# A change to a kernel

A Trainium2 kernel in raw Bass. Each change is traced through the code before it is run; then its result is given, and at the end why.

## The inputs

From the reference program:

~~~python
D_MODEL = 1024
BATCH = 1
SEQ = 256
DEPTH = 2
N_MIXERS = 4
Q_BLOCK = 128
GATHER_CHUNK = 16
MAX_POS_OFFSET = 4096
MLA_HEADS = 8
MLA_NOPE = 128
MLA_ROPE = 64
MLA_V = 128
MLA_Q_RANK = 256
MLA_KV_RANK = 256
ROPE_BASE = 10000.0
MOBA_HEADS = 8
MOBA_HD = 128
MOBA_BLOCK = 256
MOBA_TOPK = 3
NSA_HEADS = 8
NSA_GROUPS = 2
NSA_HD = 128
NSA_CMP_LEN = 32
NSA_CMP_STRIDE = 16
NSA_SEL_BLOCK = 64
NSA_SEL_TOPN = 16
NSA_WINDOW = 512
NSA_FORCE_BONUS = 100.0
SB_HEADS = 8
SB_HD = 128
D_FF = 2816
CONV_W = 3
LN_EPS = 1e-5
RMS_EPS = 1e-6
NEG = -1e30
TINY = 1e-30
DEEPNORM_ALPHA = (2 * DEPTH) ** 0.25
DEEPNORM_BETA = (8 * DEPTH) ** -0.25
HEAD_DIM = 64
A_Q_HEADS = 8
A_KV_HEADS = 2
A_GROUP = A_Q_HEADS // A_KV_HEADS
WINDOW = 128
BLOCK = 128
B_HEADS = 8
A_WIDTH = A_Q_HEADS * HEAD_DIM
A_KV_WIDTH = A_KV_HEADS * HEAD_DIM
B_WIDTH = B_HEADS * HEAD_DIM
ATTN_WIDTH = A_WIDTH + B_WIDTH
ATTN_IN = sum(ATTN_SPLITS)
REL_BUCKETS = 32
REL_MAX_EXACT = 16
REL_MAX_DIST = 128
LRU_BLOCKS = 8
def setup_inputs(seed=0):
    out = dict(first_inputs(seed))
    for name, value in second_inputs(seed + 1).items():
        if name != "x":
            out[name + "_2"] = value
    return out
def setup_inputs(seed=0):
    import zlib
    import numpy as np
    out = dict(_drawn_inputs(seed))
    spreads = {}
    factors = {'ffn_conv_b': 8.0,
     'mla_q_norm': 8.0,
     'mla_kv_norm': 8.0,
     'rel_bias_2': 8.0,
     'norm_g_2': 7.186,
     'ada_b_2': 3.603,
     'attn_sinks_2': 64.0,
     'attn_b_f_2': 4.105,
     'lru_conv_b_2': 6.17,
     'lru_w_a_2': 3.219,
     'lru_b_a_2': 64.0,
     'lru_b_x_2': 33.728}
    for name, (base, spread) in spreads.items():
        noise = np.random.default_rng([zlib.crc32(name.encode()), seed]).standard_normal(out[name].shape)
        drawn = base * np.exp(spread * noise) if base else spread * noise
        out[name] = __import__('jax').numpy.asarray(drawn.astype(out[name].dtype))
    for name, factor in factors.items():
        out[name] = (out[name] * factor).astype(out[name].dtype)
    return out
~~~

## The kernel

This version passes the check below. Parts that the changes do not touch are left out, as marked.

~~~python
from contextlib import ExitStack
import numpy as np
import concourse.bass as bass
from concourse import mybir
P = 128
D = 1024
KT = D // P
S = 256
QB = S // P
DFF = 2816
FT = DFF // P
FI = FT // 2
HEADS = 8
NOPE, ROPE, VD = 128, 64, 128
MLA_RANK = 256
# ... lines 16 to 18 left out
ALPHA = 4.0 ** 0.25
LN_EPS, RMS_EPS = 1e-5, 1e-6
NEG = -1e30
CAUSAL = P + S
# ... lines 23 to 34 left out
RAW = 3
UNITS = 6
UL = 1024
AHEAD = UNITS - 1
# ... lines 39 to 44 stand in the diff
C_MASK = 5 * P
C_COL = C_MASK + CAUSAL
# ... lines 47 to 81 left out
    root = HD2 ** 0.5
# ... lines 83 to 90 left out
    def cols(key, src, n0, n=256, copies=1):
# ... lines 92 to 171 left out
def build(nc, w, consts, out):
# ... lines 173 to 180 left out
    def unit0(*key):
        return 2 * chunk_of[key]
    landed, count = [], [0] * RAW
# ... lines 184 to 188 left out
    mod_landed, count = [], [0] * MODRAW
# ... lines 190 to 195 left out
    with ExitStack() as ctx:
# ... lines 197 to 199 left out
        def sem(name):
            if name not in sems:
                sems[name] = ctx.enter_context(nc.semaphore(name))
            return sems[name]
# ... lines 204 to 212 left out
        grow = sb("grow", [P, D])
# ... lines 214 to 218 left out
        bias = sb("bias", [P, 8 * S])
# ... lines 220 to 229 left out
        small = sb("small", [P, 96])
        bf = sb("bf", [16, 1])
# ... lines 232 to 238 stand in the diff
        def grid(ap, n):
            return ap.rearrange("p (n s) -> p n s", n=n)
# ... lines 241 to 257 left out
        hf = kk[:, 4 * S:12 * S]
# ... lines 259 to 267 left out
        def xrows(t, h=None):
            return x[:, t * D:(t + 1) * D] if h is None else x[:, t * D + 512 * h:t * D + 512 * h + 512]
        def qrows(t, h):
            return qz[:, t * D + 512 * h:t * D + 512 * h + 512]
        gain_row = [bias[:, 4 * S:8 * S], bias[:, 4 * S:8 * S], vv[:, 0:D], vv[:, 0:D]]
        offset_row = [vv[:, 0:D], kk[:, 8 * S:12 * S], vv[:, D:2 * D], vv[:, D:2 * D]]
        final_row = kk[:, 8 * S:12 * S]
        last_unit = [unit0("mla_o", 3) + 1, unit0("ffo", 0, FI - 1) + 1, unit0("moba_o", 3) + 1,
# ... lines 276 to 291 stand in the diff
            for name, n in rows:
                pcol[name] = cols[:, at:at + n]
# ... lines 294 to 316 left out
        turn_of = {key: n for n, key in enumerate(turn_keys)}
# ... lines 318 to 321 left out
        def _(sp):
# ... lines 323 to 351 left out
            for t in range(2):
                for h in range(2):
                    sp.wait_ge(sem("out_rows"), 2 * t + h + 1)
                    sp.dma_start(out[0, t * P:(t + 1) * P, 512 * h:512 * h + 512], qrows(t, h)).then_inc(
# ... lines 356 to 359 left out
        def _(pool):
# ... lines 361 to 371 left out
            pool.dma_start(relb[0:BUCKETS, :], w["rel_bias_2"]).then_inc(sem("relb_in"), 16)
# ... lines 373 to 379 stand in the diff
                if h >= 2:
# ... lines 381 to 386 left out
            for h in range(2, HEADS):
                alibi_table(h)
                if h in (4, 7):
                    n = 7 * KT - 1 + (h - 4) // 3
                    modulation(n, n + 1)
            modulation(7 * KT + 1, 7 * KT + 2)
            pool.wait_ge(sem("head_out"), 16)
            pool.wait_ge(sem("x_updated"), 2)
# ... lines 395 to 403 stand in the diff
            modulation(8 * KT + VZ, len(mods))
# ... lines 405 to 410 left out
        def _(pe):
# ... lines 412 to 423 left out
            def columns_chunk(key, dst, a, width=256, e=None, heads=None):
                u0 = unit0(*key)
                step = min(width, P)
                for u in (u0, u0 + 1):
                    start_unit(u)
# ... lines 429 to 435 stand in the diff
                            at = k * width + f * step
                            ins = feature_product(dst[0:step, f * S:(f + 1) * S], u,
                                                  lambda r: r[:, at:at + step], tiles(a[0], kt, kt + 1),
                                                  tiles(a[1], kt, kt + 1), kt == 0 and f == 0, kt == KT - 1)
# ... lines 440 to 444 left out
            def turn(key):
                n = turn_of[key]
                if n >= 4:
                    pe.wait_ge(sem("turn_read"), n - 3)
                return bank[n % 4]
            def fold(g, b, parts=range(4)):
                pe.wait_ge(sem("mod_summed"), mod_end[g])
                for part in parts[:mod_width[g] // (4 * P)]:
                    n = fold_n[0]
                    if n >= 2:
                        pe.wait_ge(sem("fold_summed"), n - 1)
                    if part in row_parts.get(g, ()):
                        ins = pe.matmul(bank[b[n % 2]][:, :], ones[:, :], modacc[g][:, part * 512:part * 512 + 512],
                                        start=True, stop=True)
                    else:
                        for i in range(4):
                            at = (4 * part + i) * P
                            ins = pe.transpose(bank[b[n % 2]][:, i * P:(i + 1) * P], modacc[g][:, at:at + P], ident)
# ... lines 463 to 469 stand in the diff
                    for m in range(KT):
                        if m % 4 == 0:
                            if t and m == 0:
# ... lines 473 to 479 stand in the diff
            def attention(kind, scores, value, pair):
                h0 = HEAD[kind]
# ... lines 482 to 529 left out
            def out_projection(name, g=None, parts=range(4)):
                u0 = unit0(name, 0)
                ready = heads[name]
                for kt in range(KT - TAIL):
                    start_unit(u0 + kt)
                    pe.wait_ge(sem("o_ready"), ready[kt])
                    for t, h in ((0, 1), (1, 0), (0, 0), (1, 1)) if kt == 0 else BLOCKS:
                        if kt == 0 and name in ("mla_o", "moba_o") and t == h:
                            pe.wait_ge(sem("o_ready"), ready[6 + t])
                        ins = row_block(u0 + kt, (o_hi, o_lo), kt, t, h, kt == 0, False)
                    ins.then_inc(sem("w_used"), 1)
                if g is not None:
                    fold(g, (0, 1), parts)
                for kt in range(KT - TAIL, KT):
                    start_unit(u0 + kt)
                    pe.wait_ge(sem("o_ready"), ready[kt])
                for t, h in BLOCKS:
                    for kt in range(KT - TAIL, KT):
                        ins = row_block(u0 + kt, (o_hi, o_lo), kt, t, h, False, kt == KT - 1)
                        if (t, h) == BLOCKS[-1] and kt < KT - 1:
                            ins.then_inc(sem("w_used"), 1)
                    ins.then_inc(sem("w_used" if (t, h) == BLOCKS[-1] else "acc_done"), 1)
            def ffn(l):
                for i in range(FI + 1):
                    n = l * FI + i
                    if i < FI:
# ... lines 556 to 560 left out
                            pe.wait_ge(sem("ff_gated"), n)
# ... lines 562 to 569 stand in the diff
                        u0 = unit0("ffo", l, i - 1)
                        pe.wait_ge(sem("ff_g_ready"), n)
                        slot = lambda u: 2 * ((n - 1) % 2) + u - u0
                        if i < FI:
# ... lines 574 to 580 left out
                        else:
# ... lines 582 to 588 left out
                            row_block(unit0("ffo", l, FI - 2) + 1, (o_hi, o_lo), held, 1, 1, False, False).then_inc(sem("w_used"), 1)
                            row_block(u0, (o_hi, o_lo), slot(u0), 1, 1, False, False).then_inc(sem("w_used"), 1)
                            row_block(u0 + 1, (o_hi, o_lo), slot(u0 + 1), 1, 1, False, True).then_inc(sem("w_used"), 1)
# ... lines 592 to 618 left out
            pe.wait_ge(sem("fold_summed"), 4)
# ... lines 620 to 717 left out
            pe.wait_ge(sem("turn_read"), 12)
# ... lines 719 to 733 left out
            pe.wait_ge(sem("turn_read"), turn_of[("a_kv", 0)] + 1)
# ... lines 735 to 743 left out
            pe.wait_ge(sem("turn_read"), turn_of[("b_v", 1)] + 1)
# ... lines 745 to 752 left out
            attention("fgt",
                      lambda h: [(tiles(qz, 4 + h // 2, 5 + h // 2), tiles(kk, 4 + h, 5 + h)),
                                 (rstd[:, S:2 * S], tiles(bias, h, h + 1))],
                      lambda h, t: vtile(t, 4 + h), True)
            pe.wait_ge(sem("shifted"), 32)
# ... lines 758 to 764 stand in the diff
                end_chunk(columns_chunk(key, turn(key), (h_hi, h_lo), e=None if m else 5))
# ... lines 766 to 768 left out
            pe.wait_ge(sem("turn_read"), turn_of[("l_gate", LRU_EARLY - 1)] + 1)
            for i, name in enumerate(("w_a", "w_x")):
                u0 = unit0(name, 0)
# ... lines 772 to 788 left out
        def _(act):
            nxt = [0]
            def ahead(u):
                while nxt[0] <= min(u, NU - 1):
                    v = nxt[0]
                    if v % 2 == 0:
                        act.wait_ge(sem(f"w_in{v // 2 % RAW}"), landed[v // 2])
                    if v >= UNITS:
                        act.wait_ge(sem("w_used"), v - UNITS + 1)
                    act.activation(hi(v), raw_unit(v), ACT.Copy).then_inc(sem("w_hi_ready"), 1)
                    nxt[0] += 1
# ... lines 800 to 803 left out
            def h_high(e, m, src):
                act.activation(tiles(h_hi, m, m + 1), tiles(src, m, m + 1), ACT.Identity,
                               bias=lncol[:, 16 * e + 8 + m:16 * e + 9 + m],
                               scale=lncol[:, 16 * e + m:16 * e + m + 1]).then_inc(sem("h_hi_ready"), 1)
            def gate_bias(p):
                act.dma_start(grow[:, :], gate_row[p].broadcast_to([P, D])).then_inc(sem("grow_in"), 16)
            def ln_rows(n):
                act.dma_start(gain_row[n], w["ln_g"][n // 2, n % 2:n % 2 + 1, :].broadcast_to([P, D])).then_inc(
                    sem("rows_in"), 16)
                act.dma_start(offset_row[n], w["ln_b"][n // 2, n % 2:n % 2 + 1, :].broadcast_to([P, D])).then_inc(
# ... lines 814 to 833 stand in the diff
                    act.wait_ge(sem("h_evicted"), 8 * i + m + 1)
                    act.activation(tiles(h_hi, m, m + 1), tiles(hf, m, m + 1), ACT.Copy).then_inc(
                        sem("h_hi_act"), 1)
                act.wait_ge(sem("coefs"), e + 1)
# ... lines 838 to 877 stand in the diff
                h0 = HEAD[kind]
                ahead(first_unit + AHEAD)
                sc = SCALE[kind]
                for t in range(HEADS + 3):
                    if t < HEADS:
# ... lines 883 to 886 left out
                        act.activation(p[:, 0:P], p[:, 0:P], ACT.Exp, bias=st[:, 2:3], scale=sc,
                                       accum_out=st[:, 4:5]).then_inc(sem("exped"), 1)
                        act.activation(p[:, P:CAUSAL], p[:, P:CAUSAL], ACT.Exp, bias=st[:, 3:4], scale=sc,
                                       accum_out=st[:, 5:6]).then_inc(sem("exped"), 1)
                        if kind == "swa":
                            act.activation(st[:, 8:10], st[:, 2:4], ACT.Exp,
                                           bias=sinks[:, t:t + 1]).then_inc(sem("sink_ready"), 1)
                    if 1 <= t < HEADS + 1:
# ... lines 895 to 898 left out
                        act.activation(p[:, 0:P], p[:, 0:P], ACT.Copy, scale=st[:, 6:7]).then_inc(
                            sem("prob_part"), 1)
                        act.activation(p[:, P:CAUSAL], p[:, P:CAUSAL], ACT.Copy, scale=st[:, 7:8]).then_inc(
# ... lines 902 to 908 left out
                            act.wait_ge(sem("ebias_out"), 16)
# ... lines 910 to 922 left out
            def ffn(l):
                w2, cb = pcol[f"conv_w{l}"], pcol[f"conv_b{l}"]
                for i in range(FI):
                    n = l * FI + i
                    product("ffa", l, i)
                    for t in range(2):
                        f = 2 * i + t
                        s = 2 * (n % 2) + t
                        act.activation(tiles(conv, s, s + 1), bank[0][:, t * S:(t + 1) * S], ACT.Identity,
                                       bias=cb[:, f:f + 1], scale=w2[:, 2 * FT + f:2 * FT + f + 1]).then_inc(
# ... lines 933 to 937 left out
                    if i == FI - 1:
                        sqrt_table()
                    product("ffb", l, i)
# ... lines 941 to 947 stand in the diff
            act.wait_ge(sem("c_turned"), 1)
# ... lines 949 to 1037 left out
                    sem("turn_read"), 1)
                if i == 0:
                    act.wait_ge(sem("x_updated"), 1)
                    act.wait_ge(sem("h_ready"), 24)
# ... lines 1042 to 1045 left out
                act.activation(dst, grid(b[:, :], 2), ACT.Copy).then_inc(sem("turn_read"), 1)
# ... lines 1047 to 1056 left out
            act.activation(tiles(kk, 8, 10), b[:, :], ACT.Copy).then_inc(sem("turn_read"), 1)
            b = turned(("f", 0))
            act.wait_ge(sem("attn_in"), 16 * 3)
            act.activation(prob[0:16, 0:S], b[0:16, 0:S], ACT.Identity, bias=bf[:, :]).then_inc(sem("turn_read"), 1)
# ... lines 1061 to 1064 left out
                    act.activation(tiles(qz, at, at + 2), b[:, :], ACT.Copy).then_inc(sem("turn_read"), 1)
# ... lines 1066 to 1076 left out
                    sem("turn_read"), 1)
# ... lines 1078 to 1086 left out
                        last.then_inc(sem("turn_read" if o and t else "bv_part"), 1)
# ... lines 1088 to 1097 left out
                    sem("turn_read"), 1)
# ... lines 1099 to 1113 left out
                    act.wait_ge(sem("h_ready"), 48)
# ... lines 1115 to 1121 left out
                act.activation(prob[:, m * 512:(m + 1) * 512], b[:, :], ACT.Silu).then_inc(sem("turn_read"), 1)
# ... lines 1123 to 1146 left out
                act.activation(tiles(kk, 2 * m, 2 * m + 2), b[:, :], ACT.Silu).then_inc(sem("turn_read"), 1)
# ... lines 1148 to 1155 left out
        def _(dve):
            nxt, mod_n, fold_n, chain = [0], [0], [0], [0]
            def link(ins):
                chain[0] += 1
                ins.then_inc(sem("vec_step"), 1)
                dve.wait_ge(sem("vec_step"), chain[0])
            def magnitude(dst, src):
                return dve.scalar_tensor_tensor(dst, src, -1.0, src, ALU.mult, ALU.max)
            def ahead(u):
                while nxt[0] <= min(u, NU - 1):
                    v = nxt[0]
                    dve.wait_ge(sem("w_hi_ready"), v + 1)
                    dve.tensor_tensor(lo(v), raw_unit(v), hi(v).bitcast(F32), ALU.subtract).then_inc(
                        sem("w_lo_ready"), 1)
                    nxt[0] += 1
# ... lines 1171 to 1189 left out
                            dve.wait_ge(sem("fold_turned"), parts_before[last_sum[g] + 1])
# ... lines 1191 to 1196 left out
            def fold(g, b, parts=range(4)):
                width = mod_width[g] // (4 * P)
                rows = row_parts.get(g, ())
                for part in parts[:width]:
                    n = fold_n[0]
                    dve.wait_ge(sem("fold_turned"), n + 1)
                    src = bank[b[n % 2]][:, :]
                    if part in rows:
                        dve.wait_ge(sem("grow_in"), 16 * gate_of[g] + 16)
                        dst = grow[:, part % 2 * 512:part % 2 * 512 + 512]
                        dve.tensor_tensor(dst, src, dst, ALU.add).then_inc(sem("fold_summed"), 1)
                    else:
                        at = 16 * g + 4 * part
                        dve.tensor_reduce(modc[:, at:at + 4], src.rearrange("p (i c) -> p i c", i=4),
                                          AX.X, ALU.add).then_inc(sem("fold_summed"), 1)
                    fold_n[0] += 1
                own = [part for part in range(width) if part not in rows]
                if not own or own[-1] not in parts:
                    return
                dve.wait_ge(sem("fold_summed"), fold_n[0])
                name, r, n = fold_bias[g]
                at = 16 * g + 4 * own[0]
                link(dve.tensor_tensor(modc[:, at:at + n], modc[:, at:at + n], pcol[name][:, r:r + n], ALU.add))
            def mod8(g, half):
                return modc[:, 16 * g + 8 * half:16 * g + 8 * half + 8]
            def coefficients(e, shift, scale, gain=None, offset=None):
                cs, ct = lncol[:, 16 * e:16 * e + 8], lncol[:, 16 * e + 8:16 * e + 16]
                link(dve.tensor_scalar(cs, scale, 1.0, None, ALU.add))
                if offset is not None:
                    link(dve.tensor_tensor(ct, offset, cs, ALU.mult))
                    link(dve.tensor_tensor(ct, ct, shift, ALU.add))
                else:
                    link(dve.tensor_copy(ct, shift))
                if gain is not None:
                    link(dve.tensor_tensor(cs, cs, gain, ALU.mult))
                dve.nop().then_inc(sem("coefs"), 1)
            def h_full(e, m, src):
                dve.tensor_scalar(tiles(hf, m, m + 1), src, lncol[:, 16 * e + m:16 * e + m + 1],
                                  lncol[:, 16 * e + 8 + m:16 * e + 9 + m], ALU.mult, ALU.add).then_inc(
                                      sem("h_full"), 1)
            def h_low(e, m):
                dve.wait_ge(sem("h_full"), 8 * e + m + 1)
                dve.wait_ge(sem("h_hi_ready"), 8 * e + m + 1)
                dve.tensor_tensor(tiles(h_lo, m, m + 1), tiles(hf, m, m + 1),
                                  tiles(h_hi, m, m + 1).bitcast(F32), ALU.subtract).then_inc(sem("h_ready"), 1)
# ... lines 1242 to 1248 stand in the diff
                if b == 0:
                    dve.wait_ge(sem("fold_summed"), fold_n[0])
                if b < 3:
                    dve.wait_ge(sem("acc_done"), 3 * p + b + 1)
# ... lines 1253 to 1282 stand in the diff
                    else:
                        dve.wait_ge(sem("h_hi_act"), 4 * i + m // 2 + 1)
                    dve.tensor_tensor(tiles(h_lo, m, m + 1), tiles(hf, m, m + 1),
# ... lines 1286 to 1318 stand in the diff
                def finished(t):
                    for h in range(2):
                        dve.scalar_tensor_tensor(xrows(t, h), xrows(t, h), nst(t, N_R),
                                                 offset_row[3][:, 512 * h:512 * h + 512], ALU.mult,
# ... lines 1323 to 1346 stand in the diff
                ahead(first_unit + AHEAD)
                for t in range(HEADS + 4):
                    if t < HEADS:
# ... lines 1350 to 1369 left out
                        else:
                            dve.tensor_scalar(st[:, 2:4], st[:, 0:2], -SCALE[kind], None, ALU.mult).then_inc(
# ... lines 1372 to 1380 left out
                    if t >= 4 and not pair:
                        h = t - 4
                        dve.wait_ge(sem("o_hi_ready"), h0 + h + 1)
                        dve.tensor_tensor(tiles(o_lo, h, h + 1), bank[(4, 7)[h % 2]][:, 0:S],
                                          tiles(o_hi, h, h + 1).bitcast(F32), ALU.subtract).then_inc(
# ... lines 1386 to 1391 stand in the diff
                    n = l * FI + i
                    s = 2 * (n % 2)
                    product("ffa", l, i)
                    for t in range(2):
# ... lines 1396 to 1398 left out
                        dve.scalar_tensor_tensor(c[:, 1:S], a[:, 0:S - 1], w01[:, FT + f:FT + f + 1], c[:, 1:S],
                                                 ALU.mult, ALU.add).then_inc(sem("ff_tap"), 1)
                    for t in range(2):
# ... lines 1402 to 1404 left out
                        dve.scalar_tensor_tensor(c[:, 2:S], a[:, 0:S - 2], w01[:, f:f + 1], c[:, 2:S],
                                                 ALU.mult, ALU.add).then_inc(sem("ff_conv"), 1)
# ... lines 1407 to 1410 left out
                    dve.wait_ge(sem("ff_g_hi"), n + 1)
# ... lines 1412 to 1431 stand in the diff
                link(dve.reciprocal(a, a))
# ... lines 1433 to 1438 left out
            def angles(dst, quarter):
                link(dve.tensor_scalar(turns, angle, 1 / (2 * np.pi), quarter, ALU.mult, ALU.add))
                link(dve.tensor_scalar(turns, turns, MAGIC, None, ALU.add))
                link(dve.tensor_scalar(turns, turns, -MAGIC, None, ALU.add))
                src = angle
                for part in TURN:
                    link(dve.scalar_tensor_tensor(dst, turns, -part, src, ALU.mult, ALU.add))
# ... lines 1446 to 1451 stand in the diff
            dve.wait_ge(sem("pos_in"), 16 * 2)
# ... lines 1453 to 1497 left out
            for j in range(2):
# ... lines 1499 to 1505 left out
                dve.tensor_tensor(tiles(of, 2 * j, 2 * j + 2), tiles(kk, 8, 10), tiles(kk, 10, 12),
                                  ALU.add).then_inc(sem("q_rotated"), 1)
# ... lines 1508 to 1512 left out
            causal = lambda t: (mask[:, 0:P], mask[:, P:CAUSAL])
            for t, (a, b) in enumerate(((0, P), (P, CAUSAL))):
                link(dve.tensor_scalar(dist[:, a:b], pos[:, 0:b - a], posq[:, t:t + 1], None, ALU.subtract))
                link(magnitude(dist[:, a:b], dist[:, a:b]))
                dve.tensor_tensor(dist[:, a:b], dist[:, a:b], mask[:, a:b], ALU.subtract).then_inc(
# ... lines 1518 to 1530 left out
            for i in range(12):
# ... lines 1532 to 1539 stand in the diff
                      lambda t: (alibi[t % 2][:, 0:P], alibi[t % 2][:, P:CAUSAL]))
# ... lines 1541 to 1553 left out
            dve.wait_ge(sem("turn_read"), turn_of[("f", 0)] + 1)
# ... lines 1555 to 1582 left out
            link(dve.scalar_tensor_tensor(v, q, -2.0, v, ALU.mult, ALU.add))
            link(dve.tensor_tensor_scan(rstd[0:16, 0:S], ones[0:16, 0:1].broadcast_to([16, S]), v, 0.0, ALU.mult,
                                        ALU.add))
            dve.tensor_scalar(rstd[:, S:2 * S], rstd[:, 0:S], const(C_COL + 4), const(C_COL + 5), ALU.mult,
# ... lines 1587 to 1593 stand in the diff
            for h in range(HEADS):
                dve.tensor_scalar(tiles(bias, h, h + 1), rstd[:, 0:S], const(C_SELF + h), const(C_SEL1 + h),
# ... lines 1596 to 1602 stand in the diff
            link(dve.scalar_tensor_tensor(small[:, 80:88], small[:, 56:64], 2.0, small[:, 80:88], ALU.mult, ALU.add))
            link(dve.tensor_scalar(lam8, small[:, 80:88], -LRU_C, None, ALU.mult))
            def o_low(src, m, count):
                dve.wait_ge(sem("o_hi_ready"), count + m + 1)
                dve.tensor_tensor(tiles(o_lo, 2 * m, 2 * m + 2), tiles(src, 2 * m, 2 * m + 2),
                                  tiles(o_hi, 2 * m, 2 * m + 2).bitcast(F32), ALU.subtract).then_inc(
                                      sem("o_ready"), 1)
            for m in range(5):
                if m < 4:
                    product("a_gate", m)
                    dve.wait_ge(sem("turn_read"), turn_of[("a_gate", m)] + 1)
                    dve.wait_ge(sem("pair_read"), 8)
                    dve.tensor_tensor(tiles(of, 2 * m, 2 * m + 2), tiles(of, 2 * m, 2 * m + 2),
                                      prob[:, (m % 2) * 512:(m % 2 + 1) * 512], ALU.mult).then_inc(
# ... lines 1617 to 1630 stand in the diff
            low(5)
            cw = pcol["conv2_w"]
            def xc_low(m):
                dve.wait_ge(sem("xc_hi"), m + 1)
                dve.tensor_tensor(tiles(o_lo, 2 * m, 2 * m + 2), tiles(kk, 2 * m, 2 * m + 2),
                                  tiles(o_hi, 2 * m, 2 * m + 2).bitcast(F32), ALU.subtract).then_inc(
                                      sem("xc_ready"), 1)
            for m in range(4):
# ... lines 1639 to 1653 left out
                dve.nop().then_inc(sem("turn_read"), 1)
# ... lines 1655 to 1686 left out
                dve.wait_ge(sem("turn_read"), turn_of[("l_gate", m)] + 1)
# ... lines 1688 to 1721 left out
~~~

## The check

Each version is built for the chip and then run in the instruction-level simulator with its race detector on. The run must end, and the outputs must be finite and agree with the reference within bounds. A version can fail by a data race, a semaphore race, a deadlock, NaN or inf, wrong values, a read of memory that it has not written, or a refusal by the build. The simulator fills memory that was never written with NaN and refuses most reads of bytes that still belong to an earlier tile.

## Change 1, to the kernel above

~~~diff
--- before.py
+++ after.py
@@ -39,6 +39,7 @@
 MODRAW = 2
 LRU_EARLY = 1
 SD = 3
+SKEW = 8
 TAIL = 3
 VZ = 10
 C_ID, C_SWAP32, C_SWAP64, C_DUP, C_DUPS = (i * P for i in range(5))
@@ -232,7 +233,7 @@
         rstd = sb("rstd", [P, 2 * S])
         relb = sb("relb", [BUCKETS + 1, 8])
         posq_i = sb("posq_i", [P, 2], I32)
-        ebias = nc.dram_tensor("ebias", [8, P, CAUSAL], F32, kind="Internal").ap()
+        ebias = nc.dram_tensor("ebias", [8, SKEW, CAUSAL], F32, kind="Internal").ap()
         bank = [ctx.enter_context(nc.psum_tensor(f"bank{i}", [P, 512], F32)) for i in range(8)]
         def tiles(t, a, b):
             return t[:, a * S:b * S]
@@ -276,16 +277,20 @@
                      unit0("ffo", 1, FI - 1) + 1, unit0("attn_o", 3) + 1, unit0("lru_o", 3) + 1]
         gate_row = [w["mod_b"][0:1, 2 * D:3 * D], w["mod_b"][0:1, 5 * D:6 * D], w["mod_b"][1:2, 2 * D:3 * D],
                     w["mod_b"][1:2, 5 * D:6 * D], w["ada_b_2"][0:1, 2 * D:3 * D], w["ada_b_2"][1:2, 2 * D:3 * D]]
-        N_BN, N_MEAN, N_VAR, N_STD, N_R, N_NB, N_SS, N_DUMMY = 0, 12, 13, 14, 15, 16, 17, 20
+        N_SUM, N_SQ, N_PIVOT, N_MEAN, N_DIFF, N_ND, N_OFF, N_STD, N_R, N_NB = 0, 2, 4, 5, 6, 7, 8, 9, 10, 11
+        N_DUMMY, N_EPS = 20, 21
         turn_index = {n: i for i, n in enumerate(sorted((0, 1, 2, 4, 5)))}
         def nst(t, a, n=1):
             return nstat[:, 24 * t + a:24 * t + a + n]
         norm_src = {0: "x", 1: "x", 2: "x", 4: "q", 5: "q"}
         norm_h = {0: 1, 1: 2, 2: 3, 4: 4, 5: 5}
-        turned_at = {1: 0, 2: 0, 3: 0, 4: 0, 5: 2}
-        def h_slot(e, m):
-            b = bank[(turned_at[e] + m // 2) % 4]
-            return b[:, (m % 2) * S:(m % 2 + 1) * S]
+        norm_projection = {0: 0, 1: 1, 2: 2, 4: 3, 5: 4}
+        def stage(name, n):
+            return sem(name + ("_rows" if n == 4 else ""))
+        def order(n):
+            return 0 if n == 4 else n - (n > 4)
+        def h_slot(m):
+            return bank[4 + m // 2][:, (m % 2) * S:(m % 2 + 1) * S]
         pcol = {}
         for b, rows in enumerate(PB):
             at = b * P
@@ -373,7 +378,7 @@
             modulation(early[-1] + 1, KT)
             pool.wait_ge(sem("bias_row"), 1)
             pool.dma_start(ebias, probT[0:8, 0:CAUSAL].rearrange("h (q j) -> h q j", q=1).broadcast_to(
-                [8, P, CAUSAL])).then_inc(sem("ebias_out"), 16)
+                [8, SKEW, CAUSAL])).then_inc(sem("ebias_out"), 16)
             modulation(KT, 4 * KT)
             pool.wait_ge(sem("dist_ready"), 2)
             def alibi_table(h):
@@ -395,9 +400,9 @@
             pool.wait_ge(sem("ebias_out"), 16)
             pool.wait_ge(sem("alibi"), 8)
             pool.wait_ge(sem("q_rotated"), 2)
-            for h in range(8):
-                src = bass.AP(ebias.tensor, h * P * CAUSAL + P - 1, [[CAUSAL - 1, P], [1, S]])
-                pool.dma_start(tiles(bias, h, h + 1), src).then_inc(sem("bias_in"), 16)
+            for a in range(0, P, SKEW):
+                src = bass.AP(ebias.tensor, P - 1 - a, [[CAUSAL - 1, SKEW], [SKEW * CAUSAL, 8], [1, S]])
+                pool.dma_start(grid(bias[a:a + SKEW, :], 8), src).then_inc(sem("bias_in"), 16)
             modulation(7 * KT + 2, 8 * KT + VZ)
             pool.wait_ge(sem("x_updated"), 4)
             pool.memset(vv[:, :], 0.0).then_inc(sem("vv_zero"), 1)
@@ -429,7 +434,7 @@
                     for k in range(4):
                         kt = 4 * (u - u0) + k
                         if e is not None:
-                            pe.wait_ge(sem("h_ready"), 8 * e + (kt + 1 if e == 0 or kt else 2))
+                            pe.wait_ge(sem("h_ready"), 8 * e + kt + 1)
                         if heads is not None:
                             pe.wait_ge(sem("o_ready"), heads[kt])
                         for f in range(width // step):
@@ -463,7 +468,6 @@
                     ins.then_inc(sem("fold_turned"), 1)
                     fold_n[0] += 1
             def norm_turns(n):
-                e = norm_h[n]
                 src = x if norm_src[n] == "x" else qz
                 i = turn_index[n]
                 for t in range(2):
@@ -473,7 +477,9 @@
                                 pe.wait_ge(sem("xn_dve"), i + 1)
                             else:
                                 pe.wait_ge(sem("xn_act"), 3 * i + 1 + (2 if t else m // 4))
-                        ins = pe.transpose(h_slot(e, m)[:, t * P:(t + 1) * P], src[:, t * D + m * P:t * D + (m + 1) * P],
+                        if t == 0 and m % 2 == 0:
+                            pe.wait_ge(sem("acc_read"), 4 * norm_projection[n] + m // 2 + 1)
+                        ins = pe.transpose(h_slot(m)[:, t * P:(t + 1) * P], src[:, t * D + m * P:t * D + (m + 1) * P],
                                            ident)
                         if t and m % 2:
                             ins.then_inc(sem("xn_turned"), 1)
@@ -562,8 +568,8 @@
                         end_chunk(columns_chunk(("ffb", l, i), bank[1], (h_hi, h_lo)))
                     if l == 0 and i == FI - 3:
                         fold(3, (2, 3))
-                    if i in (FI - 2, FI - 1):
-                        fold((4, 7)[l], (2, 3), (0, 1) if i == FI - 2 else (2, 3))
+                    if i in (FI - 3, FI - 2):
+                        fold((4, 7)[l], (2, 3), (0, 1) if i == FI - 3 else (2, 3))
                     if l == 1 and i == 1:
                         fold(6, (2, 3), (2, 3))
                     if i:
@@ -758,7 +764,9 @@
             for m in range(4):
                 key = ("a_gate", m)
                 end_chunk(columns_chunk(key, turn(key), (h_hi, h_lo)))
-            out_projection("attn_o", 9)
+            pe.wait_ge(sem("turn_read"), turn_of[("a_gate", 1)] + 1)
+            fold(9, (2, 3))
+            out_projection("attn_o")
             norm_turns(5)
             for m in range(4):
                 key = ("xr", m)
@@ -814,20 +822,31 @@
                     sem("rows_in"), 16)
             def sqrt_table():
                 act.activation(nst(0, N_DUMMY), ones[:, 0:1], ACT.Sqrt)
-            def root(n, t, eps, scale):
-                act.wait_ge(sem("var_ready"), 2 * n + t + 1)
-                act.activation(nst(t, N_STD), nst(t, N_VAR), ACT.Sqrt, bias=eps, scale=scale).then_inc(
-                    sem("rooted"), 1)
+            def squares(n, t, h, centre=False):
+                if centre:
+                    ins = act.activation(qrows(t, h), xrows(t, h), ACT.Square, bias=nst(t, N_PIVOT),
+                                         accum_out=nst(t, N_SQ + h))
+                else:
+                    ins = act.activation(qrows(t, h), xrows(t, h), ACT.Square, accum_out=nst(t, N_SQ + h))
+                ins.then_inc(stage("squared", n), 1)
+            def centred_squares(n, t, h):
+                if h == 0:
+                    act.wait_ge(sem("pivot"), 2 * n + t + 1)
+                else:
+                    act.wait_ge(sem("z_ready"), 4 * n + 2 * t + 2)
+                squares(n, t, h, True)
+            def root(n, t):
+                act.wait_ge(stage("squared", n), 4 * order(n) + 2 * t + 2)
+                act.wait_ge(stage("offset_ready", n), 2 * order(n) + t + 1)
+                act.activation(nst(t, N_STD), nst(t, N_SQ + 1), ACT.Sqrt, bias=nst(t, N_OFF), scale=1.0 / D).then_inc(
+                    stage("rooted", n), 1)
             def normed(n, t, h):
-                act.wait_ge(sem("recip_ready"), 2 * n + t + 1)
+                act.wait_ge(stage("recip_ready", n), 2 * order(n) + t + 1)
                 if norm_src[n] == "x":
                     ins = act.activation(xrows(t, h), xrows(t, h), ACT.Identity, bias=nst(t, N_NB), scale=nst(t, N_R))
                 else:
                     ins = act.activation(qrows(t, h), xrows(t, h), ACT.Copy, scale=nst(t, N_R))
                 ins.then_inc(sem("xn_act"), 1)
-            def squares(t, h):
-                act.activation(qrows(t, h), xrows(t, h), ACT.Square, accum_out=nst(t, N_SS + h)).then_inc(
-                    sem("squared"), 1)
             def evict(n):
                 e, i = norm_h[n], turn_index[n]
                 def high(m):
@@ -838,40 +857,55 @@
                 for m in range(KT):
                     if m % 2 == 0:
                         act.wait_ge(sem("xn_turned"), 4 * i + m // 2 + 1)
-                    act.activation(tiles(hf, m, m + 1), h_slot(e, m), ACT.Identity,
+                    act.activation(tiles(hf, m, m + 1), h_slot(m), ACT.Identity,
                                    bias=lncol[:, 16 * e + 8 + m:16 * e + 9 + m],
                                    scale=lncol[:, 16 * e + m:16 * e + m + 1]).then_inc(sem("h_evicted"), 1)
                     if m and m % 2 == 0:
                         high(m - 1)
                 high(KT - 1)
             def layer_norm(n):
-                for t in range(2):
-                    root(n, t, LN_EPS, 1.0)
-                    for h in range(t, 2):
-                        normed(n, t, h)
+                centred_squares(n, 0, 0)
+                centred_squares(n, 0, 1)
+                root(n, 0)
+                centred_squares(n, 1, 0)
+                normed(n, 0, 0)
+                normed(n, 0, 1)
+                centred_squares(n, 1, 1)
+                root(n, 1)
+                normed(n, 1, 1)
                 evict(n)
+            def rms_squares(n, p, t):
+                for h in range(2):
+                    act.wait_ge(sem("z_ready"), 4 * p + 2 * t + h + 1)
+                    squares(n, t, h)
             def rms_norm(n, p):
-                for t in range(2):
-                    for h in range(2):
-                        act.wait_ge(sem("z_ready"), 4 * (p - 4) + 2 * t + h + 1)
-                        squares(t, h)
-                    root(n, t, RMS_EPS, 1.0 / D)
-                    if n == 5:
-                        for h in range(t, 2):
-                            normed(n, t, h)
+                rms_squares(n, p, 0)
+                root(n, 0)
                 if n == 5:
+                    normed(n, 0, 0)
+                    normed(n, 0, 1)
+                rms_squares(n, p, 1)
+                root(n, 1)
+                if n == 5:
+                    normed(n, 1, 1)
                     evict(n)
             def layer_then_rms_norm():
-                for t in range(2):
-                    root(3, t, LN_EPS, 1.0)
-                    if t:
-                        root(4, 0, RMS_EPS, 1.0 / D)
+                def row_squares(t):
                     for h in range(2):
                         act.wait_ge(sem("x_full"), 2 * t + h + 1)
-                        squares(t, h)
+                        squares(4, t, h)
+                centred_squares(3, 0, 0)
+                centred_squares(3, 0, 1)
+                root(3, 0)
+                centred_squares(3, 1, 0)
+                row_squares(0)
+                root(4, 0)
+                centred_squares(3, 1, 1)
+                root(3, 1)
+                row_squares(1)
                 normed(4, 0, 0)
                 normed(4, 0, 1)
-                root(4, 1, RMS_EPS, 1.0 / D)
+                root(4, 1)
                 normed(4, 1, 1)
                 evict(4)
             def attention(kind, pair, first_unit):
@@ -941,7 +975,7 @@
                     act.wait_ge(sem("ff_gated"), n + 1)
                     act.activation(tiles(o_hi, s, s + 2), tiles(gated, s, s + 2), ACT.Copy).then_inc(
                         sem("ff_g_hi"), 1)
-                    if l == 1 and i == 2:
+                    if l == 1 and i == 5:
                         act.wait_ge(sem("x_updated"), 3)
                         ln_rows(3)
                 ahead(last_unit[2 * l + 1] + TAIL)
@@ -1242,7 +1276,7 @@
             def out_projection(name, after=lambda i: None):
                 u0 = unit0(name, 0)
                 for i in range(4):
-                    ahead(min(u0 + 2 * i + 1 + AHEAD, u0 + KT - 1 + TAIL))
+                    ahead(min(u0 + 2 * i + 1 + AHEAD, u0 + KT - 1 + TAIL - 1))
                     after(i)
             def block_sum(p, b, layer):
                 t, h = b // 2, b % 2
@@ -1253,30 +1287,44 @@
                 else:
                     dve.wait_ge(sem("w_used"), last_unit[p] + 1)
                 tmp = prob[:, 512 * (b % 2):512 * (b % 2) + 512]
-                link(dve.tensor_tensor(tmp, bank[4 + b][:, :], grow[:, 512 * h:512 * h + 512], ALU.mult))
+                dve.tensor_tensor(tmp, bank[4 + b][:, :], grow[:, 512 * h:512 * h + 512], ALU.mult).then_inc(
+                    sem("acc_read"), 1)
+                dve.wait_ge(sem("acc_read"), 4 * p + b + 1)
                 if layer:
-                    link(dve.scalar_tensor_tensor(xrows(t, h), xrows(t, h), ALPHA, tmp, ALU.mult, ALU.add))
-                    link(dve.bn_stats(nst(t, N_BN + 6 * h, 6), xrows(t, h)))
+                    dve.scalar_tensor_tensor(xrows(t, h), xrows(t, h), ALPHA, tmp, ALU.mult, ALU.add,
+                                             accum_out=nst(t, N_SUM + h)).then_inc(sem("z_ready"), 1)
                 else:
                     dve.tensor_tensor(xrows(t, h), xrows(t, h), tmp, ALU.add).then_inc(sem("z_ready"), 1)
-            def variance(n, t):
-                dve.bn_aggr(nst(t, N_MEAN, 2), nst(t, N_BN, 12)).then_inc(sem("var_ready"), 1)
-                dve.wait_ge(sem("var_ready"), 2 * n + t + 1)
-            def mean_square(n, t, count):
-                dve.wait_ge(sem("squared"), count)
-                dve.tensor_tensor(nst(t, N_VAR), nst(t, N_SS), nst(t, N_SS + 1), ALU.add).then_inc(
-                    sem("var_ready"), 1)
+            def pivot(n, t):
+                dve.wait_ge(sem("z_ready"), 4 * n + 2 * t + 1)
+                dve.tensor_scalar(nst(t, N_PIVOT), nst(t, N_SUM), -2.0 / D, None, ALU.mult).then_inc(sem("pivot"), 1)
+            def offset(n, t):
+                dve.wait_ge(sem("z_ready"), 4 * n + 2 * t + 2)
+                link(dve.tensor_scalar(nst(t, N_DIFF), nst(t, N_SUM + 1), nst(t, N_SUM), 1.0 / D, ALU.subtract,
+                                       ALU.mult))
+                link(dve.scalar_tensor_tensor(nst(t, N_ND), nst(t, N_DIFF), nst(t, N_DIFF), nst(0, N_EPS), ALU.mult,
+                                              ALU.subtract))
+                dve.wait_ge(stage("squared", n), 4 * order(n) + 2 * t + 1)
+                dve.scalar_tensor_tensor(nst(t, N_OFF), nst(t, N_SQ), 1.0 / D, nst(t, N_ND), ALU.mult,
+                                         ALU.subtract).then_inc(stage("offset_ready", n), 1)
+                dve.tensor_scalar(nst(t, N_MEAN), nst(t, N_SUM), nst(t, N_SUM + 1), 1.0 / D, ALU.add, ALU.mult)
+            def rms_offset(n, t):
+                dve.wait_ge(stage("squared", n), 4 * order(n) + 2 * t + 1)
+                dve.tensor_scalar(nst(t, N_OFF), nst(t, N_SQ), 1.0 / D, RMS_EPS, ALU.mult, ALU.add).then_inc(
+                    stage("offset_ready", n), 1)
             def inverse(n, t):
-                dve.wait_ge(sem("rooted"), 2 * n + t + 1)
+                dve.wait_ge(stage("rooted", n), 2 * order(n) + t + 1)
                 ins = dve.reciprocal(nst(t, N_R), nst(t, N_STD))
                 if n < 3:
                     link(ins)
                     ins = dve.tensor_scalar(nst(t, N_NB), nst(t, N_MEAN), nst(t, N_R), -1.0, ALU.mult, ALU.mult)
-                ins.then_inc(sem("recip_ready"), 1)
-                dve.wait_ge(sem("recip_ready"), 2 * n + t + 1)
+                ins.then_inc(stage("recip_ready", n), 1)
+                dve.wait_ge(stage("recip_ready", n), 2 * order(n) + t + 1)
             def low(n):
                 i = turn_index[n]
                 for m in range(KT):
+                    if m == 4:
+                        ahead(last_unit[norm_projection[n]] + TAIL)
                     dve.wait_ge(sem("h_evicted"), 8 * i + m + 1)
                     if m % 2 == 0:
                         link(dve.tensor_copy(tiles(h_hi, m, m + 1), tiles(hf, m, m + 1)))
@@ -1286,33 +1334,42 @@
                                       tiles(h_hi, m, m + 1).bitcast(F32), ALU.subtract).then_inc(sem("h_ready"), 1)
             def layer_norm(n):
                 block_sum(n, 0, True)
+                pivot(n, 0)
                 block_sum(n, 1, True)
-                variance(n, 0)
+                offset(n, 0)
                 block_sum(n, 2, True)
+                pivot(n, 1)
                 inverse(n, 0)
                 block_sum(n, 3, True)
-                variance(n, 1)
+                offset(n, 1)
                 inverse(n, 1)
                 dve.tensor_scalar(xrows(1, 0), xrows(1, 0), nst(1, N_MEAN), nst(1, N_R), ALU.subtract,
                                   ALU.mult).then_inc(sem("xn_dve"), 1)
                 low(n)
-            def update(n):
+            def update(n, step):
+                t = step % 2
                 dve.wait_ge(sem("rows_in"), 32 * n + 32)
-                for t in range(2):
+                if step < 2:
                     link(dve.tensor_tensor(xrows(t), xrows(t), gain_row[n], ALU.mult))
-                for t in range(2):
-                    link(dve.tensor_tensor(xrows(t), xrows(t), offset_row[n], ALU.add))
-                dve.nop().then_inc(sem("x_updated"), 1)
+                else:
+                    ins = dve.tensor_tensor(xrows(t), xrows(t), offset_row[n], ALU.add)
+                    if t:
+                        ins.then_inc(sem("x_updated"), 1)
+                        dve.wait_ge(sem("x_updated"), n + 1)
+                    else:
+                        link(ins)
             def rms_norm(n, p):
-                for t in range(2):
-                    for h in range(2):
-                        block_sum(p, 2 * t + h, False)
-                        if t and h == 0:
-                            inverse(n, 0)
-                    mean_square(n, t, 4 * (p - 3) + 2 * t + 2)
+                block_sum(p, 0, False)
+                block_sum(p, 1, False)
+                rms_offset(n, 0)
+                block_sum(p, 2, False)
+                inverse(n, 0)
+                block_sum(p, 3, False)
+                rms_offset(n, 1)
                 inverse(n, 1)
             def layer_then_rms_norm():
                 def centered(t):
+                    dve.wait_ge(sem("squared"), 12 + 2 * t + 2)
                     for h in range(2):
                         link(dve.scalar_tensor_tensor(xrows(t, h), xrows(t, h), nst(t, N_MEAN),
                                                       gain_row[3][:, 512 * h:512 * h + 512], ALU.subtract, ALU.mult))
@@ -1323,24 +1380,26 @@
                                                  ALU.add).then_inc(sem("x_full"), 1)
                 dve.wait_ge(sem("rows_in"), 128)
                 block_sum(3, 0, True)
+                pivot(3, 0)
                 block_sum(3, 1, True)
-                variance(3, 0)
+                offset(3, 0)
+                block_sum(3, 2, True)
+                pivot(3, 1)
                 centered(0)
-                block_sum(3, 2, True)
                 inverse(3, 0)
                 finished(0)
                 block_sum(3, 3, True)
-                variance(3, 1)
+                offset(3, 1)
+                rms_offset(4, 0)
                 centered(1)
-                mean_square(4, 0, 2)
                 inverse(3, 1)
                 finished(1)
                 inverse(4, 0)
-                mean_square(4, 1, 4)
+                rms_offset(4, 1)
                 inverse(4, 1)
                 dve.wait_ge(sem("x_full"), 4)
+                dve.tensor_scalar(qrows(1, 0), xrows(1, 0), nst(1, N_R), None, ALU.mult).then_inc(sem("xn_dve"), 1)
                 dve.nop().then_inc(sem("x_updated"), 1)
-                dve.tensor_scalar(qrows(1, 0), xrows(1, 0), nst(1, N_R), None, ALU.mult).then_inc(sem("xn_dve"), 1)
                 low(4)
             def attention(kind, pair, first_unit, mod_steps, bias_of):
                 h0 = HEAD[kind]
@@ -1386,6 +1445,11 @@
                                               sem("o_ready"), 1)
                     if t in mod_steps:
                         modulate(1)
+            def entry(l):
+                if l == 0:
+                    coefficients(2, mod8(4, 0), mod8(4, 1), pcol["ln_g"][:, 8:16], pcol["ln_b"][:, 8:16])
+                else:
+                    coefficients(4, mod8(7, 0), mod8(7, 1), pcol["norm_g"][:, 0:8])
             def ffn(l):
                 w01 = pcol[f"conv_w{l}"]
                 for i in range(FI):
@@ -1412,20 +1476,18 @@
                     dve.tensor_tensor(tiles(o_lo, s, s + 2), tiles(gated, s, s + 2),
                                       tiles(o_hi, s, s + 2).bitcast(F32), ALU.subtract).then_inc(
                                           sem("ff_g_ready"), 1)
-                    if i >= FI - 2:
-                        fold((4, 7)[l], (2, 3), (0, 1) if i == FI - 2 else (2, 3))
-                    if i == 0:
-                        update(2 * l)
+                    if i < 4:
+                        update(2 * l, i)
                     if l == 1 and i == 1:
                         fold(6, (2, 3), (2, 3))
                     if l == 0 and i == FI - 3:
                         fold(3, (2, 3))
+                    if i in (FI - 3, FI - 2):
+                        fold((4, 7)[l], (2, 3), (0, 1) if i == FI - 3 else (2, 3))
+                    if i == FI - 2:
+                        entry(l)
                     modulate(((2, 2, 2, 2, 2, 2, 2, 2, 1, 1, 0), (1, 2, 1, 2, 1, 1, 1, 1, 1, 1, 1))[l][i])
-                if l == 0:
-                    coefficients(2, mod8(4, 0), mod8(4, 1), pcol["ln_g"][:, 8:16], pcol["ln_b"][:, 8:16])
-                else:
-                    coefficients(4, mod8(7, 0), mod8(7, 1), pcol["norm_g"][:, 0:8])
-                ahead(last_unit[2 * l + 1] + TAIL)
+                ahead(last_unit[2 * l + 1] + TAIL - 1)
             def log1p(dst, e, t):
                 a, b = t
                 link(dve.tensor_scalar(a, e, 2.0, None, ALU.add))
@@ -1446,6 +1508,7 @@
                     src = dst
                 link(dve.tensor_scalar(dst, dst, quarter * 2 * np.pi, PI_DOWN, ALU.add, ALU.min))
                 dve.tensor_scalar(dst, dst, -PI_DOWN, None, ALU.max).then_inc(sem("turned_angles"), 1)
+            link(dve.memset(nst(0, N_EPS), LN_EPS))
             dve.memset(relb[BUCKETS:BUCKETS + 1, :], NEG).then_inc(sem("ones"), 1)
             dve.wait_ge(sem("c_act"), 1)
             modulate(3)
@@ -1532,8 +1595,8 @@
                 product("moba_in", i)
                 if i in (6, 7):
                     fold(5, (5, 6), (0, 1) if i == 6 else (2, 3))
-                if i == 3:
-                    update(1)
+                if 3 <= i < 7:
+                    update(1, i - 3)
                 if i < 11:
                     modulate(1)
             attention("moba", False, unit0("moba_o", 0), (2, 5, 8),
@@ -1587,7 +1650,7 @@
                               ALU.add).then_inc(sem("decay_ready"), 1)
             for m in range(2):
                 product("b_v", m)
-            dve.wait_ge(sem("bias_in"), 16 * 8)
+            dve.wait_ge(sem("bias_in"), 16 * (P // SKEW))
             dve.wait_ge(sem("attn_in"), 16 * 3)
             attention("swa", True, unit0("a_gate", 0), (),
                       lambda t: (tiles(bias, t, t + 1)[:, P:S], tiles(bias, t, t + 1)))
@@ -1596,7 +1659,7 @@
                                   ALU.mult, ALU.add).then_inc(sem("decay_ready"), 1)
             lam, lab, lex = pcol["lam"], small[:, 40:48], small[:, 48:56]
             magnitude(lab, lam).then_inc(sem("lam_abs"), 1)
-            attention("fgt", True, unit0("a_gate", 0), (2,), causal)
+            attention("fgt", True, unit0("a_gate", 0), (2, 5), causal)
             dve.wait_ge(sem("lam_exp"), 1)
             log1p(small[:, 56:64], lex, (small[:, 64:72], small[:, 72:80]))
             link(dve.tensor_scalar(small[:, 80:88], lam, -1.0, 0.0, ALU.mult, ALU.max))
@@ -1617,14 +1680,13 @@
                                           sem("head_gated"), 1)
                 if m:
                     o_low(of, m - 1, 16)
-                if m in (1, 2):
+                if m == 1:
                     modulate(1)
+            fold(9, (2, 3))
+            coefficients(5, mod8(9, 0), mod8(9, 1), pcol["norm_g"][:, 8:16])
             def after_attention(i):
                 if i < 2:
                     modulate(2)
-                if i == 2:
-                    fold(9, (0, 1))
-                    coefficients(5, mod8(9, 0), mod8(9, 1), pcol["norm_g"][:, 8:16])
             out_projection("attn_o", after_attention)
             rms_norm(5, 4)
             dve.tensor_scalar(qrows(1, 0), xrows(1, 0), nst(1, N_R), None, ALU.mult).then_inc(sem("xn_dve"), 1)
~~~

### Trace

1. The hunks, in order.
- `SKEW = 8`; `ebias` shrinks to [8, 8, 384] with its write and skewed read; `bias_in` now counts 16 DMAs.
- `nstat` columns are renumbered, with `N_EPS` new; `h_slot` moves from banks 0-3 to banks 4-7; `stage` names the semaphores and `order` goes into their counts.
- PE: the `h_ready` wait drops its special case; `norm_turns` waits on the new `acc_read`; the folds of 4 and 7 move to i = 8, 9; fold 9 moves ahead of `attn_o`, in banks 2 and 3.
- ACT: centred squares into `qrows` replace the bn statistics; `ln_rows(3)` moves to i = 5.
- DVE: `ahead` limits, `block_sum`, `pivot`, `offset`, `update` in four steps, `entry`, and moved modulates.

2. Does the small `ebias` give the same table? The old partition q read row q, column 127-q+j. The new partition a+r reads row r, column 127-a-r+j, and all rows are equal copies. At a = 0, r = 0, j = 255 the column is 382, below 384. At a = 120, r = 7 it is 0. The destination is 8 partitions × 8 × 256, with partitions in dim 0. The 16 DMAs give 256, and the wait is 16 * (128 // 8) = 256. Pool still waits on `ebias_out`. The table and its count are right.

3. Is the variance algebra right? `N_PIVOT` = -2·S0/1024, minus the mean of the first 512 columns. `N_DIFF` = (S1-S0)/1024, which is mean minus pivot. `N_ND` = diff² - eps and `N_OFF` = SQ0/D - diff² + eps. The root takes SQ1/D + OFF, so variance + eps. `N_MEAN` = (S0+S1)/D. `N_EPS` is written by the linked memset before any use. Columns 0 to 11, 20 and 21 fit the stride of 24.

4. Counts for `layer_norm(0)`: `z_ready` 1 → pivot 1 → square, `squared` 1 → offset(0,0), whose wait is 1, → `offset_ready` 1. `root` needs `squared` 2 and `offset_ready` 1. For t = 1: pivot 2, `squared` 3, `offset_ready` 2, `squared` 4. For n = 5, `order` is 4, so `squared` starts from 16, after four layer norms; n = 4 counts on the `_rows` semaphores. `rms_squares(5, 4, t)` waits `z_ready` from 17, and projections 0 to 3 gave 16. These agree.

5. Can `layer_then_rms_norm` deadlock or overwrite? ACT runs squares 13, 14, root(3,0), square 15, row squares 1 and 2, root(4,0), square 16, root(3,1), row squares 3 and 4, two `normed`, root(4,1). DVE gives offset(3,0) after 13, centred(0) after 14, `x_full` 1 and 2, offset(3,1) after 15, rms_offset(4,0) after row square 1, centred(1) after 16. Square 16 needs root(4,0), which needs `offset_ready_rows` 1, issued before DVE waits. No cycle. `N_SQ` of t = 0 is overwritten after `offset_ready` 7; `N_OFF` after `rooted` 7; `N_STD` after `x_full`, which follows the reciprocal.

6. `N_MEAN` is written with no semaphore. Is it read too early? The Trainium skill, on VectorE, says a same-engine read-after-write is unsafe with nothing between, and that a semaphore or one intervening DVE op removes it. In `layer_norm`, for t = 1, the linked reciprocal stands between write and read. In layer 3, t = 1, rms_offset(4,0) stands between, and `squared` 16 implies root(4,0), which waited on that op. For t = 0, `block_sum` stands between, with its `acc_read` wait. Ordered.

7. Centred squares now write `qrows` in layers 0 to 3. Could PE still read `qz`? Square (0,0) follows `z_ready`, hence `acc_done`, hence the attention matmuls issued before it on PE. The remaining PE work reads `o_hi` and `o_lo`. Any alias of `qz` stands in left-out lines. Writes to x by `normed`, `centered` and `xn_dve` follow the squares through `recip_ready`, the explicit wait or `rooted`.

8. Banks 4-7 for the turns: each holds accumulator block b, read by the multiply that increments `acc_read` to 4p+b+1. PE waits exactly 4p + m//2 + 1 before its first transpose there. For p = 2, m = 6, that is 12, the fourth block of projection 2. ACT reads bank 4+k only after `xn_turned` 4i+k+1, when PE has left it. The next chunks go to bank[0] or `turn` banks 0-3, and wait for all eight `h_ready` of that norm before anything accumulates in 4-7. So a kt = 0 wait of 8e+1 meets no shared bank. The PSUM rule by bank and quadrant is kept.

9. `ahead`: the last projection unit is u0+7; DVE goes to u0+9 before the sums and to u0+10 inside `low`. ACT's limit there already had to reach u0+10 for DVE's former limit. Unit u0+10 needs `w_used` = u0+5, meaning units to u0+4, released before the tail. No cycle.

10. `update`: steps 0, 1 scale and 2, 3 add; `x_updated` n+1 follows step 3, and step 2 is linked. ffn1 finishes at i = 3, before ACT's `ln_rows(3)` at i = 5. `update(1)` ends at moba i = 6; `offset_row[1]` is kk tiles 8-11. Pool waits `x_updated` 2 before it loads bias. In layer 3 the `nop` follows the `x_full` 4 wait, so the vv memset is safe.

11. Folds moved earlier: is the sum there? The PE wait is `mod_end[g]`, and DVE folds before its own modulate. If a group is 8 steps, fold(5) at moba_in i = 6 needs 48, of which 6 came in moba_in, so ffn 0 ended at 42 or more. It adds 18, of which 16 precede i = 8, so at least 40 stand there and group 4 needs 40. For group 7, at least 56 + 10 = 66 against 64. Both sides fold in the same order with the same banks. `entry` follows at i = 9, after parts 2 and 3.

12. Fold 9: four modulates that used to precede it now follow. DVE gives two in fgt and one in a_gate. Whether group 9 is complete depends on left-out modulates and `mod_end`; the printed lines show no shortage. For banks 2 and 3, the old `turned_at[5] = 2` puts the next turn in bank 2, so a_gate 0 and 1 hold banks 2 and 3, which the `turn_read` wait frees.

13. New operands: `accum_out` on `scalar_tensor_tensor` and `tensor_scalar` with one [P, 1] pointer and an immediate are ordinary VectorE forms, in SBUF.

14. Weighing: the riskiest access is PE's transposes into banks 4-7, closed by `acc_read`; the open point is fold 9's `mod_end`, where a shortage would be a deadlock. Nothing printed fails, so the forecast is a pass.

Verdict before the run: it passes the check (chance of passing: 77 in 100).

### Result

The version passed the check. It also gave the right result on a Trainium2 chip.

## Why change 1 passed

A near version failed with a data race:

~~~text
PsumBankConflict: PSUM bank conflict (core 0): DVE READ(bank5) and the earlier PE WRITE(bank5) both use PSUM bank 5, partitions 0-31, and nothing orders them: the earlier instruction is PE instruction #4785 and engine DVE is only synchronized with PE instructions through #4778.
Prior Instruction I-6160 :  PE Matmult out=[dt.float32@bank5_set:[[512, 128], [1, 512]]] in=[dt.float32r@w_hi_set+4608:[[6144, 128], [1, 512]], dt.float32r@o_lo_set:[[2048, 128], [1, 128]]] start_tensor_calc=False stop_tensor_calc=False tile_size=(128, 128) tile_position=(0, 0) 
[cut]
~~~

From that version to this one:

~~~diff
--- before.py
+++ after.py
@@ -765,5 +765,6 @@
                 key = ("a_gate", m)
                 end_chunk(columns_chunk(key, turn(key), (h_hi, h_lo)))
-            fold(9, (5, 6))
+            pe.wait_ge(sem("turn_read"), turn_of[("a_gate", 1)] + 1)
+            fold(9, (2, 3))
             out_projection("attn_o")
             norm_turns(5)
@@ -1682,5 +1683,5 @@
                 if m == 1:
                     modulate(1)
-            fold(9, (5, 6))
+            fold(9, (2, 3))
             coefficients(5, mod8(9, 0), mod8(9, 1), pcol["norm_g"][:, 8:16])
             def after_attention(i):
~~~

The easiest place to break is where fold 9's scratch banks meet `out_projection("attn_o")`. That projection accumulates in banks 4 to 7: `block_sum` reads `bank[4 + b]`, and `kt == 0` begins with `(0, 1)`, hence bank 5. PE's `fold` waits `fold_summed` only before it reuses a bank, so nothing makes PE wait for DVE's last two reads before the projection starts.

The near version folded in `(5, 6)`. Its message names a DVE read and a PE matmul on bank 5 with `o_lo` as input, and DVE is synchronized only through #4778, before #4785. The read is likely fold 9's `tensor_reduce`, the write likely the `kt == 0` block. The message supplies the rule: one bank, same partitions, nothing ordering the pair. The PSUM page of the Trainium skill says such collisions raise an error and corrupt data.

Here `fold(9, (2, 3))` stays off banks 4 to 7. On entry, `pe.wait_ge(sem("turn_read"), turn_of[("a_gate", 1)] + 1)` frees both banks, if a_gate 0 and 1 hold them (`turn_keys` is left out). On exit, the first `xr` chunk waits `h_ready` with `e=5`, and DVE raises that in `low(5)`, after its fold. `norm_turns(5)` uses banks 4 to 7 behind `acc_read`.

The trace in hindsight. Step 12 came nearest: it closed the entry to banks 2 and 3 with the `turn_read` wait. It did not ask what PE writes after the fold, which is the ordering the near version broke, so the pass was reached without closing that risk. Step 8 rightly closed the new turns in banks 4 to 7.

In step 11, under its own group size of 8, fold 6 at i = 1 follows one modulate of that loop, so by that fold alone at least 55 stand before the loop, and 55 + 10 = 65 is still above 64.

Steps 11 and 12 rested on the unprinted `mod_end`, and step 12 also on the unprinted turn order. The pass settles that fold 9 does not deadlock for want of modulates.

To carry over. When a fold through scratch PSUM banks is moved ahead of an accumulating projection, check both sides: that the banks are free on entry, and that PE's next write to them is ordered after DVE's last fold reads.
